# A change to a kernel

A Trainium2 kernel in raw Bass. Each change is traced through the code before it is run; then its result is given, and at the end why.

## The inputs

From the reference program:

~~~python
D_MODEL = 1024
BATCH = 1
SEQ = 512
DEPTH = 2
N_MIXERS = 2
N_A = (DEPTH + 1) // 2
N_B = DEPTH // 2
A_HEADS = 16
A_KV_HEADS = 4
A_GROUP = A_HEADS // A_KV_HEADS
A_HEAD_DIM = 64
A_QKV = A_HEADS * A_HEAD_DIM + 2 * A_KV_HEADS * A_HEAD_DIM
WINDOW = 128
BLK = 128
B_HEADS = 16
Q_LORA = 384
KV_LORA = 256
NOPE_DIM = 64
ROPE_DIM = 32
V_DIM = 64
B_IN = Q_LORA + KV_LORA + ROPE_DIM
ROPE_THETA = 10000.0
D_FF = int(math.ceil(8 * D_MODEL / 3 / 256) * 256)
EPS = 1e-6
NEG = -1e30
kernel_name = "hybrid_swa_sink_alibi_mla_swiglu_encoder"
_drawn_inputs = setup_inputs
def setup_inputs(seed: int = 0) -> dict:
    key = jax.random.key(seed)
    ks = jax.random.split(key, 20)
    def w(k, shape, fan_in):
        return jax.random.normal(k, shape, jnp.float32) * (fan_in ** -0.5)
    def gain(k, shape):
        return 1.0 + 0.02 * jax.random.normal(k, shape, jnp.float32)
    x = jax.random.normal(ks[0], (BATCH, SEQ, D_MODEL), jnp.float32)
    offset = jax.random.randint(ks[1], (BATCH, 1), 0, 1024, dtype=jnp.int32)
    positions = offset + jnp.arange(SEQ, dtype=jnp.int32)[None, :]
    return {
        "x": x,
        "positions": positions,
        "norm_mix": gain(ks[2], (DEPTH, D_MODEL)),
        "norm_ffn": gain(ks[3], (DEPTH, D_MODEL)),
        "a_w_qkv": w(ks[4], (N_A, D_MODEL, A_QKV), D_MODEL),
        "a_sink": 0.5 * jax.random.normal(ks[5], (N_A, A_HEADS), jnp.float32),
        "a_w_o": w(ks[6], (N_A, A_HEADS * A_HEAD_DIM, D_MODEL), A_HEADS * A_HEAD_DIM),
        "b_w_in": w(ks[7], (N_B, D_MODEL, B_IN), D_MODEL),
        "b_g_q": gain(ks[8], (N_B, Q_LORA)),
        "b_g_kv": gain(ks[9], (N_B, KV_LORA)),
        "b_w_uq": w(ks[10], (N_B, Q_LORA, B_HEADS * (NOPE_DIM + ROPE_DIM)), Q_LORA),
        "b_w_ukv": w(ks[11], (N_B, KV_LORA, B_HEADS * (NOPE_DIM + V_DIM)), KV_LORA),
        "b_w_o": w(ks[12], (N_B, B_HEADS * V_DIM, D_MODEL), B_HEADS * V_DIM),
        "ffn_w_gu": w(ks[13], (DEPTH, D_MODEL, 2 * D_FF), D_MODEL),
        "ffn_w_down": w(ks[14], (DEPTH, D_FF, D_MODEL), D_FF),
        "final_norm": gain(ks[15], (D_MODEL,)),
    }
def setup_inputs(seed=0):
    import zlib
    import numpy as np
    out = dict(_drawn_inputs(seed))
    spreads = {}
    factors = {'norm_mix': 5.948,
     'norm_ffn': 2.866,
     'a_sink': 5.193,
     'b_g_q': 8.0,
     'b_g_kv': 8.0,
     'final_norm': 2.86}
    for name, (base, spread) in spreads.items():
        noise = np.random.default_rng([zlib.crc32(name.encode()), seed]).standard_normal(out[name].shape)
        drawn = base * np.exp(spread * noise) if base else spread * noise
        out[name] = __import__('jax').numpy.asarray(drawn.astype(out[name].dtype))
    for name, factor in factors.items():
        out[name] = (out[name] * factor).astype(out[name].dtype)
    return out
~~~

## The kernel

This version passes the check below. Parts that the changes do not touch are left out, as marked.

~~~python
from contextlib import ExitStack
import numpy as np
import concourse.bass as bass
from concourse import mybir
F32 = mybir.dt.float32
F32R = mybir.dt.float32r
I32 = mybir.dt.int32
ALU = mybir.AluOpType
ACT = mybir.ActivationFunctionType
AX_X = mybir.AxisListType.X
P = 128
D = 1024
KD = D // P
T = 512
NT = T // P
HEADS = 16
GROUPS = 4
HG = HEADS // GROUPS
HD = 64
WINDOW = 128
QL, KVL, ROPE, NOPE = 384, 256, 32, 64
# ... lines 22 to 28 left out
SLOT = HALF * P
# ... lines 30 to 38 left out
W_COLS = KD * P
# ... lines 40 to 53 left out
A_SCORE_BANKS = (0, 1, 2, 7)
# ... lines 55 to 78 left out
def two_pi_parts():
    rest, parts = 2.0 * np.pi, []
    for _ in range(4):
        m, e = np.frexp(rest)
        part = float(np.ldexp(np.floor(m * 2048.0), int(e) - 11))
# ... lines 84 to 86 left out
def build(nc, x, positions, norm_mix, norm_ffn, a_w_qkv, a_sink, a_w_o, b_w_in, b_g_q, b_g_kv,
          b_w_uq, b_w_ukv, b_w_o, ffn_w_gu, ffn_w_down, final_norm, out):
    ctx = ExitStack()
    with ctx:
# ... lines 91 to 97 left out
            t, place["at"] = tile_at(name, shape, dtype, place["at"])
            return t
        def region(start, specs):
            tiles, at = [], start
            for name, shape, dtype in specs:
                t, at = tile_at(name, shape, dtype, at)
                tiles.append(t)
            return tiles
        h = tile("h", [P, KD, T])
        x_hi = tile("x_hi", [P, KD, T], F32R)
        x_lo = tile("x_lo", [P, KD, T], F32R)
# ... lines 109 to 112 left out
        scratch = place["at"]
        place["at"] += scratch_size
        w_raw = [tile(f"w_raw{s}", [P, SLOT]) for s in range(2)]
        w_hi = [tile(f"w_hi{s}", [P, SLOT], F32R) for s in range(2)]
        w_lo = [tile(f"w_lo{s}", [P, SLOT], F32R) for s in range(2)]
        ident = tile("ident", [P, P])
        ones = tile("ones", [P, 2])
        rs_t = tile("rs_t", [P, T])
        rs_n = tile("rs_n", [P, 8])
        ms_n = tile("ms_n", [P, 3, 8])
        gains = tile("gains", [P, 4, KD, 1])
        g_q = tile("g_q", [P, QL // P])
        g_kv = tile("g_kv", [P, KVL // P])
        minus_sink = tile("minus_sink", [P, HEADS])
        q_gain = tile("q_gain", [P, HEADS // 2])
        sink_in = tile("sink_in", [P, HEADS])
        stat = tile("stat", [P, 3, 8])
        sums_n = tile("sums_n", [P, 8])
        lat_stat = tile("lat_stat", [P, 4, 8])
        q_scale = tile("q_scale", [P, NT])
        cos_n = tile("cos_n", [P, NT, ROPE])
# ... lines 134 to 139 stand in the diff
            region(scratch, [
                ("q_tmp", [P, 2, T], F32), ("aq_hi", [P, 2, 2, T], F32R), ("aq_lo", [P, 2, 2, T], F32R),
                ("ks_hi", [P, 2, T], F32R), ("ks_lo", [P, 2, T], F32R),
                ("kx_hi", [P, 2, T], F32R), ("kx_lo", [P, 2, T], F32R),
                ("s_a", [P, 2, HG, SA], F32),
                ("apt_hi", [P, 2, 3, T], F32R), ("apt_lo", [P, 2, 3, T], F32R),
                ("av", [P, NT, GROUPS, 2 * HD], F32R), ("oa_tmp", [P, 2 * P], F32), ("oa_sum", [P, 2 * P], F32),
                ("spare_hi", [P, W_COLS], F32R), ("spare_lo", [P, W_COLS], F32R)])
        near = [tile_at(f"near{qb}", [P, 3 * P], F32, scratch + scratch_size + qb * 4 * SLOT + 4 * W_COLS)[0]
                for qb in range(NT)]
        (k_f,) = region(scratch + 36 * 1024, [("k_f", [P, 2, T], F32)])
        q_raw0, q_raw1, q_hi0, q_hi1, q_lo0, q_lo1 = region(scratch + 49184, [
# ... lines 152 to 154 left out
        q01_raw, q01_hi, q01_lo = (q_raw0, q_raw1), (q_hi0, q_hi1), (q_lo0, q_lo1)
        pos_k, pos_q, dist_i = region(ot_start + 16 * 1024, [
            ("pos_k", [P, T], I32), ("pos_q", [P, NT], I32), ("dist_i", [P, NT, 3 * P], I32)])
# ... lines 158 to 167 left out
        bq_hi, bq_lo, bk_hi, bk_lo = region(x_start, [
            ("bq_hi", [P, HG, T], F32R), ("bq_lo", [P, HG, T], F32R),
            ("bk_hi", [P, HG, T], F32R), ("bk_lo", [P, HG, T], F32R)])
        cq_hi, cq_lo, ckv_hi, ckv_lo, q_n, bv, o_tmp, o_sum, s_b, bpt_hi, bpt_lo, rope_a = region(scratch, [
            ("cq_hi", [P, QL // P, T], F32R), ("cq_lo", [P, QL // P, T], F32R),
            ("ckv_hi", [P, KVL // P, T], F32R), ("ckv_lo", [P, KVL // P, T], F32R),
            ("q_n", [P, NT, HG * QK], F32),
            ("bv", [P, NT, HG, 2 * HD], F32R), ("o_tmp", [P, T], F32), ("o_sum", [P, T], F32),
            ("s_b", [P, 2, HG, T], F32),
            ("bpt_hi", [P, 2, NT, T], F32R), ("bpt_lo", [P, 2, NT, T], F32R),
            ("rope_a", [P, T], F32)])
        krope_t = ss1
        rope_b = rs_t
        lat, lat_sq = region(scratch + 54 * 1024, [("lat", [P, NT, B_IN], F32), ("lat_sq", [P, QL], F32)])
        banks = [ctx.enter_context(nc.psum_tensor(f"bank{i}", [P, T], F32)) for i in range(8)]
        lat_banks = [banks[b] for b in (0, 1, 2, 3, 4, 5, 2, 5)]
        first_q_banks = [banks[b] for b in (0, 6, 7, 1)]
        def sem(name):
# ... lines 186 to 191 stand in the diff
        oa_read = sem("oa_read")
        oa_rounded = sem("oa_rounded")
        q01_in = [sem("q0_in"), sem("q1_in")]
        q01_hi_ready = sem("q01_hi_ready")
        q01_ready = sem("q01_ready")
        q01_used = sem("q01_used")
        k_f_ready = sem("k_f_ready")
        k_hi_half = sem("k_hi_half")
        k_lo_half = sem("k_lo_half")
# ... lines 201 to 208 left out
        w_ready = sem("w_ready")
        w_used = sem("w_used")
# ... lines 211 to 220 left out
        pt_done = sem("pt_done")
        pt_hi_ready = sem("pt_hi_ready")
        pt_free = sem("pt_free")
        s_done = sem("s_done")
        o_done = sem("o_done")
        o_hi_ready = sem("o_hi_ready")
        o_free = sem("o_free")
        o_read = sem("o_read")
        o_rounded = sem("o_rounded")
# ... lines 230 to 235 stand in the diff
        ss_ready = sem("ss_ready")
        st_done = sem("st_done")
        ms_ready = sem("ms_ready")
        rms_n = sem("rms_n")
        rs_step = sem("rs_step")
        rs_n_ready = sem("rs_n_ready")
# ... lines 242 to 280 left out
        def f(ap):
            return ap.bitcast(F32)
        third_block = {C_WOA: (spare_hi[:], spare_lo[:]),
                       C_WOB: tuple(t[:].rearrange("p k t -> p (k t)")[:, 0:W_COLS] for t in (cq_hi, cq_lo))}
        def raw_part(s, cols, kv):
            w = w_raw[s][:, 0:cols]
            return w if not kv else w.rearrange("p (b c d) -> p b c d", c=2, d=HD)
        def split_part(w, s, cols, kv):
            w = w[s][:, 0:cols]
            return w if not kv else w.rearrange("p (c b d) -> p b c d", c=2, d=HD)
# ... lines 291 to 296 left out
        K_ORDER = [6, 7, 4, 5, 0, 1, 2, 3]
        LAST = KD - 1
        T_HALVES = (slice(0, T // 2), slice(T // 2, T))
        OUT_HALVES = (slice(0, D // 2), slice(D // 2, D))
        LAST_BANKS, LAST_TURNS = (7, 6), (4, 2)
        late_sums = (banks[0][:, 0:4], banks[1][:, 0:4])
        K_HALVES = ((slice(W_COLS // 2, W_COLS), slice(0, W_COLS // 2)),
# ... lines 304 to 310 stand in the diff
        norms = [
            Norm(0, 0, None, None, (None, None), sums_n[:], O_NORM0),
            Norm(1, 2, proj_free, U_WOA, later, banks[4][:, 0:8], O_NORM1),
            Norm(2, 1, proj_free, U_DOWN0, later, banks[0][:, 0:8], None),
            Norm(3, 3, proj_free, U_WOB, later, banks[4][:, 0:8], O_NORM3),
            Norm(4, None, proj_free, U_DOWN1, later, banks[5][:, 0:8], None)]
        qkv_v = a_w_qkv[0].rearrange("(k p) (j n) -> p k j n", p=P, n=P)
        v_v = a_w_qkv[0].rearrange("(k p) n -> p k n", p=P)
# ... lines 319 to 323 left out
        ukv_v = b_w_ukv[0].rearrange("(k p) (g n) -> p k g n", p=P, n=HG * 2 * HD)
        block = ctx.enter_context(nc.Block())
        @block.sync
        def _(sp):
            def load(c2, s, src, cols):
                if not (isinstance(c2, int) and c2 == 0):
                    wait(sp, w_ready, 2 * c2 + s - 1)
# ... lines 331 to 344 stand in the diff
            with nc.allow_non_contiguous_dma(reason="positions by partition"):
                sp.dma_start(pos_q[:], positions[0].rearrange("(t p) -> p t", p=P)).then_inc(near_in, 16)
            sp.dma_start(sink_in[:], a_sink[0].partition_broadcast(P)).then_inc(near_in, 16)
            for s in range(2):
                load(C_V // 2, s, v_v[:, 4 * s:4 * s + 4, (HEADS + GROUPS) * HD:], GROUPS * HD)
            for i, g in enumerate((norm_mix[1], norm_ffn[0], norm_ffn[1])):
                load_gain(i + 1, g, small_in)
            with nc.allow_non_contiguous_dma(reason="gains by partition"):
                sp.dma_start(g_q[:], b_g_q[0].rearrange("(k p) -> p k", p=P)).then_inc(small_in, 16)
                sp.dma_start(g_kv[:], b_g_kv[0].rearrange("(k p) -> p k", p=P)).then_inc(small_in, 16)
            sp.wait_ge(ks_ready, 2)
            for src, dst in ((ks_hi, kx_hi), (ks_lo, kx_lo)):
                for half in range(2):
                    there, here = slice((1 - half) * HD, (2 - half) * HD), slice(half * HD, (half + 1) * HD)
                    sp.dma_start(f(dst[there, :, :]), f(src[here, :, :])).then_inc(kx_in, 16)
            for g in range(1, GROUPS):
                for s in range(2):
                    load(C_Q // 2 + g - 1, s, qkv_v[:, :, 2 * g + s, :], P)
# ... lines 363 to 377 left out
            sp.wait_ge(w_used, C_WOA + 1)
            with nc.allow_non_contiguous_dma(reason="positions by partition"):
                sp.dma_start(pos_r[:], positions[0].rearrange("(t p) -> p t", p=P)).then_inc(pos_in, 16)
# ... lines 381 to 387 left out
            sp.wait_ge(w_used, C_WOB + 1)
# ... lines 389 to 392 left out
            for t in range(2):
                sp.wait_ge(out_ready[t], 1)
                sp.dma_start(ov[:, t, :], out_n[:, t, :]).then_inc(out_sent, 16)
            for piece, cols in enumerate(OUT_HALVES):
                for t in (2, 3):
                    sp.wait_ge(out_ready[t % 2], 2 + piece)
                    sp.dma_start(ov[:, t, cols], out_n[:, t, cols]).then_inc(out_sent, 16)
            sp.wait_ge(out_sent, 16 * (2 + 4))
        @block.gpsimd
        def _(pool):
            def w_split_hi(c2, s, cols, kv=False):
                wait(pool, w_in[s], 16 * c2 + 16)
                if not (isinstance(c2, int) and c2 == 0):
                    wait(pool, w_used, 2 * c2 + s - 1)
# ... lines 407 to 417 left out
            pool.memset(sums_n[:], 1.0).then_inc(ss_ready, KD)
            pool.memset(ident[:], 0.0).then_inc(pool_consts, 1)
            pool.wait_ge(pool_consts, 1)
            pool.affine_select(out=ident[:], in_=ident[:], compare_op=ALU.not_equal, fill=1.0, base=0,
                               pattern=[[-1, P]], channel_multiplier=1).then_inc(pool_consts, 1)
            for s in range(2):
                pool.wait_ge(w_in[s], 16)
# ... lines 425 to 431 stand in the diff
                k0, nk = A_KB[qb]
                pool.tensor_tensor(dist_i[:, qb, 0:nk * P], pos_k[:, k0 * P:(k0 + nk) * P],
                                   pos_q[:, qb:qb + 1].to_broadcast([P, nk * P]), ALU.subtract).then_inc(near_p, 1)
            for s in range(2):
                w_split_hi(C_V // 2, s, 4 * GROUPS * HD)
# ... lines 437 to 454 left out
            def a_w_lo(c2, s):
                pool.wait_ge(w_hi_ready, 2 * c2 + s + 1)
                pool.wait_ge(w_ready, 2 * c2 + s)
                pool.tensor_tensor(w_lo[s][:, 0:W_COLS], w_raw[s][:, 0:W_COLS], f(w_hi[s][:, 0:W_COLS]), ALU.subtract)                     .then_inc(w_ready, 1)
# ... lines 459 to 467 left out
            def a_o_split(b):
# ... lines 469 to 472 left out
                pool.tensor_tensor(ot_lo_q[:, b // NT, :, b % NT, :], oa_sum_q, f(hi), ALU.subtract).then_inc(o_free, 1)
            def third_hi(c0):
# ... lines 475 to 477 left out
                if c0 == C_WOA:
                    pool.wait_ge(w_used, C_Q + 1)
# ... lines 480 to 542 left out
            def ffn_half(layer, half, n, next_cols):
                c2 = ((C_FFN0, C_FFN1)[layer] + half * C_HALF) // 2
                j0 = (2 * layer + half) * HALF
                def hidden(j, cols, first=False, second=False):
# ... lines 547 to 554 left out
                    pool.tensor_tensor(gate_s[:], gate_s[:], rs_t[:], ALU.mult).then_inc(silu_rs_ready, 1)
# ... lines 556 to 614 left out
            for hd in (2, 3):
                pool.wait_ge(krope_pool, hd - 1)
                pool.tensor_tensor(bk_lo[NOPE:QK, hd, :], krope_t[NOPE:QK, :], f(bk_hi[NOPE:QK, hd, :]),
                                   ALU.subtract).then_inc(krope_pool, 1)
# ... lines 619 to 628 left out
            def o_split(pair):
# ... lines 630 to 632 left out
                pool.tensor_tensor(ot_lo[:, pair, :], o_sum[:], f(ot_hi[:, pair, :]), ALU.subtract).then_inc(o_free, 1)
            def b_w_rest(g, s):
# ... lines 635 to 638 left out
                pool.wait_ge(w_ready, 2 * c2 + s)
                pool.tensor_tensor(split_part(w_lo, s, cols, kv), raw_part(s, cols, kv), f(split_part(w_hi, s, cols, kv)),
                                   ALU.subtract).then_inc(w_ready, 1)
# ... lines 642 to 707 left out
            pool.wait_ge(w_ready, C_WOB + 2)
            pool.tensor_tensor(lo, w_raw[0][:, 0:W_COLS], f(hi), ALU.subtract).then_inc(w_ready, 1)
            wo_phase(norms[3], C_WOB)
            ffn_half(1, 0, None, W_COLS)
            ffn_half(1, 1, norms[4], 0)
        @block.scalar
        def _(act):
            def split_x(n, m, b, src=None):
                src = h[:, m, :] if src is None else src
                wait(act, n.block_sem, n.block_base + m + 1)
                if n.gain is not None:
                    act.activation(x_hi[:, m, :], src, ACT.Copy, scale=gains[:, n.gain, m, :]) \
                        .then_inc(x_hi_ready, 1)
                if n.number or not isinstance(m, int):
                    wait(act, ss_ready, n.base + m - 1)
                act.activation(n.sq[:, b, :], src, ACT.Square).then_inc(sq_ready, 1)
# ... lines 724 to 765 stand in the diff
            act.activation(lat_stat[:, 0, 0:1], ones[:, 0:1], ACT.Exp)
            for m in range(2):
                act.wait_ge(k_f_ready, m + 1)
                act.activation(ks_hi[:, m, :], k_f[:, m, :], ACT.Copy).then_inc(kp_hi_ready, GROUPS)
            def a_q_hi(m):
                act.wait_ge(q_tmp_ready, m + 1)
                if m >= 4:
                    act.wait_ge(s_done, 16 * (m // 2 - 1))
                act.activation(aq_hi[:, m // 2 % 2, m % 2, :], q_tmp[:, m % 2, :], ACT.Copy).then_inc(q_hi_ready, 1)
            def a_v_hi(t):
                if t < NT - 1:
                    act.wait_ge(v_done, t + 1)
                else:
                    act.wait_ge(w_used, C_V + 2)
                bank = banks[6 - t % 2][:, t // 2 * GROUPS * HD:(t // 2 + 1) * GROUPS * HD]
                act.activation(av[:, t, :, 0:HD], bank.rearrange("p (g d) -> p g d", g=GROUPS), ACT.Copy,
                               scale=rs_n[:, 2 * t:2 * t + 1]).then_inc(v_hi_ready, 1)
# ... lines 783 to 790 left out
            def a_pt_hi(b, i):
                unit = a_unit(b, i)
                act.wait_ge(pt_done, unit + 1)
                if i == 0 and b >= 2:
                    act.wait_ge(o_done, b - 1)
                act.activation(apt_hi[:, b % 2, i, :], banks[3 + unit % 2][:], ACT.Copy).then_inc(pt_hi_ready, 1)
            def a_w_hi(c2, s):
                act.wait_ge(w_in[s], 16 * c2 + 16)
                act.wait_ge(w_used, 2 * c2 + s - 1)
                act.wait_ge(w_hi_ready, 2 * c2 + s)
                act.activation(w_hi[s][:, 0:W_COLS], w_raw[s][:, 0:W_COLS], ACT.Copy).then_inc(w_hi_ready, 1)
            def a_o_shift(b):
# ... lines 803 to 806 left out
                act.activation(oa_tmp[HD:P, :], banks[5][0:HD, 2 * P:4 * P], ACT.Copy).then_inc(o_hi_ready, 1)
            oa_sum_q = oa_sum[:].rearrange("p (a q) -> p a q", a=2)
            def a_o_hi(b):
                act.wait_ge(oa_read, b + 1)
                act.activation(ot_hi_q[:, b // NT, :, b % NT, :], oa_sum_q, ACT.Copy).then_inc(oa_rounded, 1)
# ... lines 812 to 882 left out
            def ffn_half(layer, half, n):
                u0 = (U_FFN0, U_FFN1)[layer] + half * C_HALF
                j0 = (2 * layer + half) * HALF
                def hidden(j, gates):
# ... lines 887 to 889 left out
                    act.activation(f_hi[:, j, :], hid[:], ACT.Copy).then_inc(f_hi_ready, 1)
# ... lines 891 to 900 left out
            act.activation(half_sin[:], ang[:], ACT.Sin, scale=0.5).then_inc(tab_a, 1)
            act.activation(sin_n[:, :, 16:32], ang[:], ACT.Sin).then_inc(tab_a, 1)
            ffn_half(0, 1, norms[2])
            def lat_copy(t):
                if t < NT - 1:
                    act.wait_ge(lat_done, t + 1)
                else:
                    act.wait_ge(w_used, C_LAT + 4)
                act.activation(lat[:, t, 0:QL], banks[2 * t][:, 0:QL], ACT.Copy).then_inc(lat_q_ready, 1)
            def lat_square(t):
# ... lines 911 to 913 left out
                act.activation(lat_sq[:], lat[:, t, 0:QL], ACT.Square, scale=QL ** -0.5,
                               accum_out=lat_stat[:, 0, t:t + 1]).then_inc(lsq_ready, 1)
            def b_pt_hi(unit, src, dst, scale):
                wait(act, pt_done, unit + 1)
                act.activation(dst, src, ACT.Copy, scale=scale).then_inc(pt_hi_ready, 1)
# ... lines 919 to 934 left out
            act.activation(lat_stat[:, 1, :], lat_stat[:, 0, :], ACT.Sqrt).then_inc(lrms_ready, 1)
# ... lines 936 to 938 left out
            def b_q_out(g, t):
                if t == 0 and g:
                    act.wait_ge(pt_done, T_B + B_Q[g - 1][3] + 1)
                u = B_PROJ_Q[g][t]
                act.wait_ge(proj_done, u + 1)
                src = banks[6 + u % 2] if g else first_q_banks[t]
                act.activation(q_n[:, t, :], src[:, 0:HG * QK], ACT.Copy,
                               scale=q_scale[:, t:t + 1]).then_inc(q_out_ready, 1)
# ... lines 947 to 952 left out
            def b_q_hi(g, hd):
                u = T_B + B_Q[g][hd]
                act.wait_ge(pt_done, u + 1)
                act.activation(bq_hi[0:QK, hd, :], banks[3 + u % 2][0:QK, :], ACT.Copy).then_inc(pt_hi_ready, 1)
# ... lines 957 to 971 left out
            act.activation(krope_t[NOPE:QK, :], banks[0][0:ROPE, :], ACT.Copy).then_inc(krope_copied, 1)
            b_q_out(0, NT - 1)
            act.wait_ge(krope_copied, 1)
            act.activation(bk_hi[NOPE:QK, 0, :], krope_t[NOPE:QK, :], ACT.Copy).then_inc(krope_hi, 1)
            def krope_copy(hd):
                act.activation(bk_hi[NOPE:QK, hd, :], krope_t[NOPE:QK, :], ACT.Copy).then_inc(krope_hi, 1)
            def expo(hd, qb):
                u = HG * hd + qb
                if hd >= 2 and qb == 0:
                    act.wait_ge(pt_done, T_B + B_T[hd - 2][3] + 1)
# ... lines 982 to 984 left out
            def pt_hi(hd, i):
                u = T_B + B_T[hd][i]
                act.wait_ge(pt_done, u + 1)
                act.activation(bpt_hi[:, hd % 2, i, :], banks[3 + u % 2][:], ACT.Copy).then_inc(pt_hi_ready, 1)
            def o_shift(hd):
# ... lines 990 to 993 left out
                act.activation(o_tmp[here, :], banks[5][there, :], ACT.Copy).then_inc(o_hi_ready, 1)
            def o_hi(pair):
                act.wait_ge(o_read, 2 * pair + 2)
                act.activation(ot_hi[:, pair, :], o_sum[:], ACT.Copy).then_inc(o_rounded, 1)
# ... lines 998 to 1123 left out
            for half in range(2):
                cols = T_HALVES[half]
                act.wait_ge(proj_free, U_DOWN1 + LAST + half + 1)
                act.wait_ge(ss_ready, norms[4].base + LAST - 1)
                act.activation(norms[4].sq[:, 1, cols], h_fin[:, 1, cols], ACT.Square).then_inc(sq_ready, 1)
# ... lines 1129 to 1138 left out
        def _(pe):
            def product(o, lh, ll, rh, rl, start, stop, mark=False):
                first = pe.matmul(o, ll, rh, start=start, stop=False)
                if mark:
                    first.then_inc(w_used, 1)
# ... lines 1144 to 1147 left out
            def project(c2, s, unit, unit_base, src_hi, src_lo, blocks=KD, ready=None):
                pe.wait_ge(w_ready, 2 * c2 + s + 1)
# ... lines 1150 to 1157 left out
                last.then_inc(w_used, 1)
            def wo_part(c0, u0, s, ks, mark=False):
                if ks[0] == 0:
                    pe.wait_ge(w_ready, c0 + s + 1)
                    pe.wait_ge(proj_free, u0 + s - 1)
                if ks[-1] < KD - 1:
                    pe.wait_ge(o_free, O_B + ks[-1] + 1)
                for k in ks:
                    wh, wl = w_block(s, P, k)
                    last = product(banks[6 + s][:], wh, wl, ot_hi[:, k, :], ot_lo[:, k, :], k == 0, k == KD - 1,
                                   mark and k == ks[0])
                if ks[-1] == KD - 1:
                    last.then_inc(w_used, 1)
# ... lines 1171 to 1176 left out
            def spread(n):
                pe.wait_ge(rs_n_ready, n.number + 1)
                if n.o_index:
                    pe.wait_ge(o_free, n.o_index)
                for t in range(NT):
                    last = pe.transpose(banks[5][:, t * P:(t + 1) * P],
# ... lines 1183 to 1244 stand in the diff
                    pe.wait_ge(proj_free, 1)
                if t == 1:
                    pe.wait_ge(o_free, O_NORM0 + 1)
                if t >= 2:
                    pe.wait_ge(v_ready, t - 1)
                cols = GROUPS * HD
                for k in range(KD):
                    if t == 0 and k % 4 == 0:
                        pe.wait_ge(w_ready, C_V + k // 4 + 1)
                    wh, wl = w_block(k // 4, cols, k % 4)
                    at = slice(t * P, (t + 1) * P)
                    last = product(banks[6 - t % 2][:, t // 2 * cols:(t // 2 + 1) * cols], x_hi[:, k, at], x_lo[:, k, at],
# ... lines 1257 to 1259 left out
                else:
                    last.then_inc(w_used, 2)
            def a_scores(b, i):
                g, n = divmod(b, NT)
                k0, nk = a_keys(b)
                if b == 0:
# ... lines 1266 to 1272 stand in the diff
                    pe.wait_ge(q_ready, 2 * g + i + 1)
                for k_low, q_low in ((False, True), (True, False), (False, False)):
                    for odd in range(2):
                        rows = slice(odd * HD, (odd + 1) * HD)
                        q = (aq_lo if q_low else aq_hi)[rows, g % 2, i, n * P:(n + 1) * P]
                        here = odd == g % 2
                        kt = (ks_lo if here else kx_lo) if k_low else (ks_hi if here else kx_hi)
                        ins = pe.matmul(banks[A_SCORE_BANKS[2 * i + odd]][:, 0:nk * P], q,
                                        kt[rows, g // 2, k0 * P:(k0 + nk) * P],
                                        start=q_low, stop=not (k_low or q_low))
                        if not (k_low or q_low):
                            ins.then_inc(s_done, 1)
            def a_turn(b, i):
# ... lines 1286 to 1295 left out
                last.then_inc(pt_done, 1)
# ... lines 1297 to 1310 left out
            def a_q_step(m, k):
                c = C_Q + m - 2
                if k == 0:
                    pe.wait_ge(w_ready, c + 1)
# ... lines 1315 to 1322 left out
                if k == KD - 1:
                    last.then_inc(w_used, 1)
            def a_wo_step(m, k):
                if k == 0:
                    pe.wait_ge(w_ready, C_WOA + m + 1)
                    if m == 0:
                        pe.wait_ge(q_tmp_ready, HEADS // 2)
# ... lines 1330 to 1404 left out
            def wo_phase(c0, u0, o_count, early):
# ... lines 1406 to 1410 left out
                pe.wait_ge(w_ready, c0 + 3)
# ... lines 1412 to 1416 left out
                third(range(early, KD)).then_inc(w_used, 1)
# ... lines 1418 to 1421 left out
            def ffn_half(layer, half, n, fin=None):
# ... lines 1423 to 1425 left out
                if n is not None:
                    def part(c, bank, blocks):
                        if blocks[0] == 0:
                            pe.wait_ge(w_ready, 2 * c2 + c + 1)
                            pe.wait_ge(proj_free, u0 if bank >= 6 else u0 - 1)
                        for k in blocks:
                            pe.wait_ge(x_ready, n.base + k + 1)
# ... lines 1433 to 1438 left out
                    part(0, 0, [KD - 1]).then_inc(w_used, 1)
                    sum_partitions(n)
                    part(1, 1, [KD - 3, KD - 2, KD - 1]).then_inc(w_used, 1)
                    part(2, 6, range(KD // 2))
                    spread(n)
                    part(2, 6, range(KD // 2, KD)).then_inc(w_used, 1)
                    part(3, 7, range(KD)).then_inc(w_used, 1)
# ... lines 1446 to 1455 left out
                def turn(m0, s):
# ... lines 1457 to 1460 left out
                    last.then_inc(pt_done, 1)
# ... lines 1462 to 1474 left out
            def last_pair(c2, down, turn):
# ... lines 1476 to 1486 left out
                def late(half):
# ... lines 1488 to 1494 left out
                    last.then_inc(pt_done, 1)
                    if half == 0:
                        pe.wait_ge(ss_ready, norms[4].base + KD)
# ... lines 1498 to 1632 left out
            def transposes(hd, i, mark=False):
# ... lines 1634 to 1642 left out
                last.then_inc(pt_done, 1)
            def values(hd, i, mark=False):
# ... lines 1645 to 1654 left out
                if mark:
                    first.then_inc(w_used, 1)
# ... lines 1657 to 1819 left out
        def _(dve):
            def w_split_lo(c2, s, cols, kv=False):
                wait(dve, w_hi_ready, 2 * c2 + s + 1)
                dve.tensor_tensor(split_part(w_lo, s, cols, kv), raw_part(s, cols, kv), f(split_part(w_hi, s, cols, kv)),
                                  ALU.subtract) \
                    .then_inc(w_ready, 1)
            def w_half_lo(c2, s, cols, part, kv=False):
                if part == 0:
                    wait(dve, w_hi_ready, 2 * c2 + s + 1)
                    at = slice(0, cols // 2)
                else:
                    at = slice(cols // 2, cols)
# ... lines 1832 to 1836 left out
                ins = dve.tensor_tensor(lo, raw, f(hi), ALU.subtract)
                if part:
                    ins.then_inc(w_ready, 1)
            def split_x_lo(n, m):
                wait(dve, x_hi_ready, n.base + m + 1)
                dve.scalar_tensor_tensor(x_lo[:, m, :], h[:, m, :], gains[:, n.gain, m, :], f(x_hi[:, m, :]),
                                         ALU.mult, ALU.subtract).then_inc(x_ready, 1)
            steps = [0]
            def rs_stepped(ins):
                steps[0] += 1
                ins.then_inc(rs_step, 1)
                dve.wait_ge(rs_step, steps[0])
            def mean_square(n):
                if n.number:
                    dve.wait_ge(st_done, n.number)
                else:
                    dve.wait_ge(x_sq_ready, NT)
                dve.tensor_scalar(ms_n[:, 0, :], n.sums, 1.0 / D, EPS, ALU.mult, ALU.add).then_inc(ms_ready, 1)
            def invert_n(n):
                if n.number:
                    mean_square(n)
# ... lines 1858 to 1863 left out
            def take_rs_t(n):
                dve.wait_ge(rs_spread, {0: 1, 1: 2, 3: 3}[n.number])
                dve.tensor_copy(rs_t[:], banks[5][:]).then_inc(o_free, 1)
                dve.wait_ge(o_free, n.o_index + 1)
            dve.memset(ones[:], 1.0).then_inc(vec_consts, 1)
# ... lines 1869 to 1911 stand in the diff
                dve.wait_ge(near_p, qb + 1)
                view = near[qb][:, 0:nk * P]
                dve.tensor_copy(view, dist_i[:, qb, 0:nk * P]).then_inc(near_v, 1)
                dve.wait_ge(near_v, 2 * qb + 1)
                dve.scalar_tensor_tensor(view, view, -1.0, view, ALU.mult, ALU.min).then_inc(near_v, 1)
            near_distance(0)
            for m in range(2):
                dve.wait_ge(k_f_ready, m + 1)
                dve.wait_ge(kp_hi_ready, GROUPS * (m + 1))
                dve.tensor_tensor(ks_lo[:, m, :], k_f[:, m, :], f(ks_hi[:, m, :]), ALU.subtract).then_inc(ks_ready, 1)
# ... lines 1922 to 1924 left out
            for s in range(2):
                w_split_lo(C_V // 2, s, 4 * GROUPS * HD)
            def a_q_out(m):
                if m < 2:
                    dve.wait_ge(q01_used, m + 1)
                else:
                    dve.wait_ge(w_used, C_Q + m - 1)
# ... lines 1932 to 1959 left out
            def a_pt_lo(b, i):
                unit = a_unit(b, i)
                dve.wait_ge(pt_hi_ready, unit - T_A + 1)
                dve.tensor_tensor(apt_lo[:, b % 2, i, :], banks[3 + unit % 2][:], f(apt_hi[:, b % 2, i, :]),
                                  ALU.subtract).then_inc(pt_free, 1)
# ... lines 1965 to 1971 left out
            def a_o_lo(b):
                dve.wait_ge(oa_rounded, b + 1)
                dve.tensor_tensor(ot_lo_q[:, b // NT, :, b % NT, :], oa_sum_q, f(ot_hi_q[:, b // NT, :, b % NT, :]),
                                  ALU.subtract).then_inc(o_free, 1)
# ... lines 1976 to 1993 left out
            dve.tensor_tensor(spare_lo[:], w_raw[0][:, 0:W_COLS], f(spare_hi[:]), ALU.subtract).then_inc(w_ready, 1)
# ... lines 1995 to 2053 left out
            dve.wait_ge(w_ready, C_WOA + 2)
# ... lines 2055 to 2060 left out
            dve.tensor_tensor(lo, w_raw[0][:, 0:W_COLS], f(hi), ALU.subtract).then_inc(w_ready, 1)
# ... lines 2062 to 2067 left out
            def add_to_h(c, bank_s, m, used, dst=None):
                wait(dve, w_used, used)
# ... lines 2070 to 2085 left out
            def ffn_half(layer, half, n, next_cols, mid=None):
                c2 = ((C_FFN0, C_FFN1)[layer] + half * C_HALF) // 2
                j0 = (2 * layer + half) * HALF
                def hidden(j, cols, first=False, second=False):
# ... lines 2090 to 2095 left out
                    def gate(j, bank):
                        wait(dve, w_used, 2 * c2 + 2 * j + 1)
                        if not (isinstance(j, int) and j0 + j == 0):
                            wait(dve, silu_ready, j0 + j)
                        dve.tensor_tensor(gate_t[:], banks[bank][:], rs_t[:], ALU.mult).then_inc(proj_free, 1)
# ... lines 2101 to 2107 left out
                    wait(dve, w_used, 2 * c2 + 2 * j + 2)
# ... lines 2109 to 2113 left out
                    dve.tensor_tensor(f_lo[:, j, :], hid[:], f(f_hi[:, j, :]), ALU.subtract).then_inc(f_ready, 1)
# ... lines 2115 to 2121 left out
                def turned(m, s):
                    wait(dve, pt_done, T_FIN + m + 1)
# ... lines 2124 to 2127 left out
                def pair(i, cols):
                    for s in range(2):
                        m = 2 * i + s
                        if final and not (isinstance(i, int) and i == 0):
                            wait(dve, pt_done, T_FIN + m - 1)
# ... lines 2133 to 2304 left out
            def b_k_lo(g, i):
                bank = banks[6 + B_PROJ_K[g][i] % 2]
                for b in range(2):
                    dve.wait_ge(kp_hi_ready, 2 * GROUPS + 4 * g + 2 * i + b + 1)
                    ins = dve.tensor_tensor(bk_lo[0:NOPE, 2 * i + b, :], bank[b * HD:(b + 1) * HD, :],
# ... lines 2310 to 2528 left out
~~~

## The check

Each version is built for the chip and then run in the instruction-level simulator with its race detector on. The run must end, and the outputs must be finite and agree with the reference within bounds. A version can fail by a data race, a semaphore race, a deadlock, NaN or inf, wrong values, a read of memory that it has not written, or a refusal by the build. The simulator fills memory that was never written with NaN and refuses most reads of bytes that still belong to an earlier tile.

## Change 1, to the kernel above

~~~diff
--- before.py
+++ after.py
@@ -134,6 +134,7 @@
         sin_n = tile("sin_n", [P, NT, ROPE])
         x_start = ot_start - 2 * 4 * KD * T
         (x_n,) = region(ot_start, [("x_n", [P, NT, D], F32)])
+        (gain_rows,) = region(scratch, [("gain_rows", [KD, P], F32)])
         (x_sq,) = region(scratch + 4 * 1024, [("x_sq", [P, NT, D], F32)])
         (q_tmp, aq_hi, aq_lo, ks_hi, ks_lo, kx_hi, kx_lo, s_a, apt_hi, apt_lo, av, oa_tmp, oa_sum,
          spare_hi, spare_lo) = \
@@ -186,6 +187,8 @@
             return ctx.enter_context(nc.semaphore(name))
         x_in = [sem(f"x_in{i}") for i in range(NT)]
         gain_in = sem("gain_in")
+        gain_turned = sem("gain_turned")
+        gain_ready = sem("gain_ready")
         small_in = sem("small_in")
         pos_in = sem("pos_in")
         near_in = sem("near_in")
@@ -230,6 +233,8 @@
         x_sq_ready = sem("x_sq_ready")
         h_act = sem("h_act")
         h_dve = sem("h_dve")
+        half_hi = sem("half_hi")
+        half_lo = sem("half_lo")
         x_hi_ready = sem("x_hi_ready")
         x_ready = sem("x_ready")
         sq_ready = sem("sq_ready")
@@ -304,7 +309,14 @@
                     (slice(0, W_COLS // 2), slice(W_COLS // 2, W_COLS)))
         K_ROUNDS = ((slice(W_COLS // 2, W_COLS * 3 // 4), slice(W_COLS * 3 // 4, W_COLS), slice(0, W_COLS // 2)),
                     K_HALVES[1])
-        X_ORDER = [2, 0, 1, 3, 4, 5, 6, 7]
+        X_BANKS = ((0, 1, 2, 3), (4, 5, 2, 3))
+        K_BANKS = ((6, 7), (0, 1))
+        def x_part(half, pos):
+            k = K_ORDER[pos]
+            return k, banks[X_BANKS[half][pos // 2]][:, k % 2 * (T // 2):(k % 2 + 1) * (T // 2)]
+        def x_pair(half, j):
+            k = K_ORDER[2 * j]
+            return slice(k, k + 2), banks[X_BANKS[half][j]][:].rearrange("p (c n) -> p c n", c=2)
         later = (sq1, ss1)
         U_DOWN0 = U_FFN0 + C_HALF + 2 * HALF
         U_DOWN1 = U_FFN1 + C_HALF + 2 * HALF
@@ -331,14 +343,13 @@
                 dst = w_raw[s][:, 0:src.shape[1] * cols].rearrange("p (k n) -> p k n", n=cols)
                 sp.dma_start(dst, src).then_inc(w_in[s], 16)
             xv = x[0].rearrange("(t p) d -> p t d", p=P)
-            for t in range(NT):
-                sp.dma_start(x_n[:, t, :], xv[:, t, :]).then_inc(x_in[t], 16)
+            for half in range(2):
+                for t in (2 * half, 2 * half + 1):
+                    sp.dma_start(x_n[:, t, :], xv[:, t, :]).then_inc(x_in[t], 16)
+                load(0, half, v_v[:, 4 - 4 * half:8 - 4 * half, HEADS * HD:(HEADS + GROUPS) * HD], GROUPS * HD)
             def load_gain(i, g, landed):
                 with nc.allow_non_contiguous_dma(reason="gains by partition"):
                     sp.dma_start(gains[:, i, :, 0], g.rearrange("(k p) -> p k", p=P)).then_inc(landed, 16)
-            load_gain(0, norm_mix[0], gain_in)
-            for s in range(2):
-                load(0, s, v_v[:, 4 - 4 * s:8 - 4 * s, HEADS * HD:(HEADS + GROUPS) * HD], GROUPS * HD)
             for i in range(2):
                 sp.dma_start(q01_raw[i][:].rearrange("p (k n) -> p k n", n=P), qkv_v[:, :, i, :]).then_inc(q01_in[i], 16)
             sp.dma_start(pos_k[:], positions[0].partition_broadcast(P)).then_inc(near_in, 16)
@@ -425,7 +436,15 @@
                 for half in K_ROUNDS[s]:
                     pool.tensor_scalar(w_hi[s][:, half], w_raw[s][:, half], 1.0, 1.0, ALU.mult, ALU.mult) \
                         .then_inc(k_hi_half, 1)
+                for part in range(2):
+                    pool.wait_ge(k_hi_half, 2 + 2 * s + part)
+                    half = K_HALVES[s][part]
+                    pool.tensor_tensor(w_lo[s][:, half], w_raw[s][:, half], f(w_hi[s][:, half]), ALU.subtract) \
+                        .then_inc(w_ready if part else k_lo_half, 1)
             pool.nop().then_inc(w_hi_ready, 2)
+            for i in range(2):
+                pool.wait_ge(q01_in[i], 16)
+                pool.tensor_scalar(q01_hi[i][:], q01_raw[i][:], 1.0, 1.0, ALU.mult, ALU.mult).then_inc(q01_hi_ready, 1)
             pool.wait_ge(near_in, 3 * 16)
             pool.wait_ge(rs_n_ready, 1)
             for qb in range(NT):
@@ -724,42 +743,39 @@
             def rms(n):
                 act.wait_ge(ms_ready, n.number + 1)
                 act.activation(ms_n[:, 1, :], ms_n[:, 0, :], ACT.Sqrt).then_inc(rms_n, 1)
+            act.dma_start(gain_rows[:], norm_mix[0].rearrange("(k p) -> k p", p=P)).then_inc(gain_in, 16)
             act.wait_ge(ss_ready, KD)
             def x_square(t):
                 act.wait_ge(x_in[t], 16)
                 act.activation(x_sq[:, t, :], x_n[:, t, :], ACT.Square, accum_out=sums_n[:, 2 * t:2 * t + 1]) \
                     .then_inc(x_sq_ready, 1)
-            def x_high(pos):
-                k = K_ORDER[pos]
-                if pos < 2:
-                    act.wait_ge(h_dve, pos + 1)
-                    src = h[:, k, :]
-                else:
-                    act.wait_ge(pt_done, pos + 1)
-                    src = banks[k][:]
-                act.activation(x_hi[:, k, :], src, ACT.Copy, scale=gains[:, 0, k, :]).then_inc(x_hi_ready, 1)
-            def take_h(m):
-                act.wait_ge(x_ready, X_ORDER.index(K_ORDER.index(m)) + 1)
-                act.activation(h[:, m, :], banks[m][:], ACT.Copy).then_inc(h_act, 1)
-            def q01_high(i):
-                act.wait_ge(q01_in[i], 16)
-                act.activation(q01_hi[i][:], q01_raw[i][:], ACT.Copy).then_inc(q01_hi_ready, 1)
+            def x_high(half, pos):
+                act.wait_ge(pt_done, 4 * half + pos // 2 + 1)
+                k, src = x_part(half, pos)
+                act.activation(x_hi[:, k, T_HALVES[half]], src, ACT.Copy, scale=gains[:, 0, k, :]).then_inc(half_hi, 1)
+            def take_h(half, j):
+                act.wait_ge(half_lo, 8 * half + 2 * j + 2)
+                ks, src = x_pair(half, j)
+                act.activation(h[:, ks, T_HALVES[half]], src, ACT.Copy).then_inc(h_act, 1)
+            act.activation(lat_stat[:, 0, 1:2], sums_n[:, 1:2], ACT.Square)
             x_square(0)
+            act.wait_ge(gain_ready, 1)
+            for pos in range(KD):
+                x_high(0, pos)
             x_square(1)
+            x_high(1, 0)
+            x_high(1, 1)
+            take_h(0, 2)
+            take_h(0, 3)
+            for pos in range(2, KD):
+                x_high(1, pos)
+            act.nop().then_inc(x_hi_ready, KD)
+            take_h(1, 1)
             x_square(2)
-            act.wait_ge(gain_in, 16)
-            for pos in X_ORDER:
-                x_high(pos)
+            take_h(1, 2)
+            take_h(1, 3)
             x_square(3)
-            q01_high(0)
-            take_h(5)
-            take_h(4)
-            take_h(3)
-            q01_high(1)
             rms(norms[0])
-            take_h(0)
-            take_h(1)
-            take_h(2)
             act.wait_ge(x_sq_ready, NT)
             act.nop().then_inc(sq_ready, KD)
             act.wait_ge(vec_consts, 1)
@@ -1183,62 +1199,103 @@
                                         rs_n[:, 2 * t:2 * t + 1].to_broadcast([P, P]), ident[:])
                 last.then_inc(rs_spread, 1)
             pe.wait_ge(pool_consts, 2)
-            def k_pair(pos, w_low, x_low):
+            def x_turn(t, j):
+                for k in K_ORDER[2 * j:2 * j + 2]:
+                    at = k % 2 * (T // 2) + t % 2 * P
+                    last = pe.transpose(banks[X_BANKS[t // 2][j]][:, at:at + P], x_n[:, t, k * P:(k + 1) * P], ident[:])
+                if t % 2:
+                    last.then_inc(pt_done, 1)
+            def k_high(half, pos):
+                pe.wait_ge(half_hi, 8 * half + pos + 1)
+                pe.wait_ge(k_hi_half, (1, 2, 3, 3, 4, 4, 5, 5)[pos])
+                for s in range(2):
+                    if half == 1 and pos == 0:
+                        pe.wait_ge(h_dve, s + 1)
+                    k_step(half, pos, s, w_hi, x_hi, pos == 0, False)
+            def k_x_low(half, pos):
+                pe.wait_ge(half_lo, 8 * half + pos + 1)
+                for s in range(2):
+                    k_step(half, pos, s, w_hi, x_lo, False, False)
+            def k_w_low(half, pos):
+                if pos % 4 < 2:
+                    pe.wait_ge(k_lo_half, pos // 4 + 1)
+                else:
+                    pe.wait_ge(w_ready, pos // 4 + 1)
+                for s in range(2):
+                    last = k_step(half, pos, s, w_lo, x_hi, False, pos == KD - 1)
+                    if half == 1 and pos == KD - 1:
+                        last.then_inc(w_used, 1)
+            def k_step(half, pos, s, w, xs, start, stop):
                 k = K_ORDER[pos]
-                if w_low:
-                    if pos < KD // 2:
-                        pe.wait_ge(*((k_lo_half, 1) if pos < 2 else (w_ready, 1)))
-                    else:
-                        pe.wait_ge(*((k_lo_half, 2) if pos < 6 else (w_ready, 2)))
-                elif x_low:
-                    pe.wait_ge(x_ready, X_ORDER.index(pos) + 1)
-                else:
-                    pe.wait_ge(x_hi_ready, X_ORDER.index(pos) + 1)
-                    pe.wait_ge(k_hi_half, (1, 2, 3, 3, 4, 4, 5, 5)[pos])
-                w = (w_lo if w_low else w_hi)[pos // 4]
-                x = (x_lo if x_low else x_hi)[:, k, :]
-                for s in range(2):
-                    if pos == 0 and not (w_low or x_low):
-                        pe.wait_ge(h_dve, s + 1)
-                    at = k % 4 * GROUPS * HD + s * P
-                    last = pe.matmul(banks[6 + s][:], w[:, at:at + P], x, start=pos == 0 and not (w_low or x_low),
-                                     stop=pos == KD - 1 and w_low)
-                    if pos == KD - 1 and w_low:
-                        last.then_inc(w_used, 1)
-            for t in range(NT):
-                pe.wait_ge(x_in[t], 16)
-                for m in K_ORDER:
-                    last = pe.transpose(banks[m][:, t * P:(t + 1) * P], x_n[:, t, m * P:(m + 1) * P], ident[:])
-                    if t == NT - 1:
-                        last.then_inc(pt_done, 1)
-            pe.wait_ge(h_dve, 1)
-            for i in range(6):
+                at = k % 4 * GROUPS * HD + s * P
+                return pe.matmul(banks[K_BANKS[half][s]][:, 0:T // 2], w[pos // 4][:, at:at + P], xs[:, k, T_HALVES[half]],
+                                 start=start, stop=stop)
+            for i in range(8):
                 pe.matmul(banks[6][:, 0:P], ident[:], ident[:], start=True, stop=True)
-            k_pair(0, False, False)
-            k_pair(1, False, False)
-            k_pair(0, False, True)
-            k_pair(2, False, False)
-            k_pair(1, False, True)
-            k_pair(3, False, False)
-            k_pair(2, False, True)
-            k_pair(3, False, True)
-            for pos in range(KD // 2):
-                k_pair(pos, True, False)
-            for pos in range(KD // 2, KD):
-                k_pair(pos, False, False)
-                k_pair(pos, False, True)
-            for pos in range(KD // 2, KD):
-                k_pair(pos, True, False)
+            pe.wait_ge(x_in[0], 16)
+            for j in range(4):
+                x_turn(0, j)
+            pe.wait_ge(gain_in, 16)
+            pe.transpose(banks[5][:, 0:KD], gain_rows[:], ident[0:KD, 0:KD]).then_inc(gain_turned, 1)
+            pe.wait_ge(x_in[1], 16)
+            for j in range(4):
+                x_turn(1, j)
+            for pos in range(4):
+                k_high(0, pos)
+            k_x_low(0, 0)
+            k_x_low(0, 1)
+            pe.wait_ge(x_in[2], 16)
+            x_turn(2, 0)
+            pe.wait_ge(gain_ready, 1)
+            x_turn(2, 1)
+            k_w_low(0, 0)
+            k_w_low(0, 1)
+            pe.wait_ge(x_in[3], 16)
+            x_turn(3, 0)
+            x_turn(3, 1)
+            k_x_low(0, 2)
+            k_x_low(0, 3)
+            k_w_low(0, 2)
+            k_w_low(0, 3)
+            k_high(1, 0)
+            k_high(1, 1)
+            k_high(0, 4)
+            k_high(0, 5)
+            k_x_low(0, 4)
+            k_x_low(0, 5)
             pe.wait_ge(h_act, 1)
-            spread(norms[0])
+            x_turn(2, 2)
+            x_turn(3, 2)
+            k_high(0, 6)
+            k_high(0, 7)
+            pe.wait_ge(h_act, 2)
+            x_turn(2, 3)
+            x_turn(3, 3)
+            k_x_low(0, 6)
+            k_x_low(0, 7)
+            for pos in range(4, KD):
+                k_w_low(0, pos)
+            k_x_low(1, 0)
+            k_x_low(1, 1)
+            k_w_low(1, 0)
+            k_w_low(1, 1)
+            for pos in range(2, KD, 2):
+                k_high(1, pos)
+                k_high(1, pos + 1)
+                k_x_low(1, pos)
+                k_x_low(1, pos + 1)
+                k_w_low(1, pos)
+                k_w_low(1, pos + 1)
             pe.wait_ge(vec_consts, 1)
-            pe.wait_ge(h_act, 3)
             for i in range(2):
                 pe.wait_ge(q01_ready, i + 1)
+                pe.wait_ge(*((h_act, 5), (h_dve, 3))[i])
                 for k in range(KD):
                     at = slice(k * P, (k + 1) * P)
                     last = product(banks[3 + i][:], q01_hi[i][:, at], q01_lo[i][:, at], x_hi[:, k, :], x_lo[:, k, :],
                                    k == 0, k == KD - 1)
+                    if i == 0 and k == 3:
+                        spread(norms[0])
                 last.then_inc(q01_used, 1)
             def a_v(t):
                 if t == 0:
@@ -1266,7 +1323,7 @@
                     pe.wait_ge(ks_ready, 2)
                     pe.wait_ge(kx_in, 4 * 16)
                     pe.wait_ge(proj_free, 2)
-                    pe.wait_ge(h_act, KD - 2)
+                    pe.wait_ge(h_act, 5)
                 else:
                     pe.wait_ge(a_read, 4 * (b - 1) + 2 * i + 2)
                 if n == 0:
@@ -1869,43 +1926,45 @@
             for i in range(HEADS):
                 dve.memset(q_gain[i % 2 * HD:(i % 2 + 1) * HD, i // 2:i // 2 + 1], HD ** -0.5 / SLOPES[i]) \
                     .then_inc(q_gain_ready, 1)
-            def x_low(pos):
-                m = K_ORDER[pos]
-                dve.wait_ge(x_hi_ready, X_ORDER.index(pos) + 1)
-                if pos < 2:
-                    dve.wait_ge(h_dve, pos + 1)
-                src = h[:, m, :] if pos < 2 else banks[m][:]
-                dve.scalar_tensor_tensor(x_lo[:, m, :], src, gains[:, 0, m, :], f(x_hi[:, m, :]),
-                                         ALU.mult, ALU.subtract).then_inc(x_ready, 1)
-            def k_low(s, part):
-                dve.wait_ge(k_hi_half, 2 + 2 * s + part)
-                half = K_HALVES[s][part]
-                dve.tensor_tensor(w_lo[s][:, half], w_raw[s][:, half], f(w_hi[s][:, half]), ALU.subtract) \
-                    .then_inc(w_ready if part else k_lo_half, 1)
+            def x_low(half, pos):
+                dve.wait_ge(half_hi, 8 * half + pos // 2 * 2 + 2)
+                k, src = x_part(half, pos)
+                dve.scalar_tensor_tensor(x_lo[:, k, T_HALVES[half]], src, gains[:, 0, k, :], f(x_hi[:, k, T_HALVES[half]]),
+                                         ALU.mult, ALU.subtract).then_inc(half_lo, 1)
+            def take_h(half, j):
+                ks, src = x_pair(half, j)
+                dve.tensor_copy(h[:, ks, T_HALVES[half]], src).then_inc(h_dve, 1)
             def q01_low(i):
                 dve.wait_ge(q01_hi_ready, i + 1)
                 dve.tensor_tensor(q01_lo[i][:], q01_raw[i][:], f(q01_hi[i][:]), ALU.subtract).then_inc(q01_ready, 1)
-            for pos in range(2):
-                dve.wait_ge(pt_done, pos + 1)
-                dve.tensor_copy(h[:, K_ORDER[pos], :], banks[K_ORDER[pos]][:]).then_inc(h_dve, 1)
-            dve.wait_ge(gain_in, 16)
-            for pos in X_ORDER[:4]:
-                x_low(pos)
-            k_low(0, 0)
-            k_low(0, 1)
-            for pos in X_ORDER[4:]:
-                x_low(pos)
-            mean_square(norms[0])
-            k_low(1, 0)
-            k_low(1, 1)
+            dve.wait_ge(gain_turned, 1)
+            dve.tensor_copy(gains[:, 0, :, 0], banks[5][:, 0:KD]).then_inc(gain_ready, 1)
+            dve.wait_ge(gain_ready, 1)
+            x_low(0, 0)
+            x_low(0, 1)
+            take_h(0, 0)
+            x_low(0, 2)
+            x_low(0, 3)
+            take_h(0, 1)
+            for pos in range(4, KD):
+                x_low(0, pos)
+            x_low(1, 0)
+            x_low(1, 1)
+            take_h(1, 0)
+            for pos in range(2, KD):
+                x_low(1, pos)
+            dve.nop().then_inc(x_ready, KD)
             dve.nop().then_inc(pt_free, KD)
             q01_low(0)
+            q01_low(1)
+            mean_square(norms[0])
             invert_n(norms[0])
-            q01_low(1)
             take_rs_t(norms[0])
             for m in range(2):
                 dve.wait_ge(w_used, m + 1)
-                dve.tensor_tensor(k_f[:, m, :], banks[6 + m][:], rs_t[:], ALU.mult).then_inc(k_f_ready, 1)
+                for half, cols in enumerate(T_HALVES):
+                    ins = dve.tensor_tensor(k_f[:, m, cols], banks[K_BANKS[half][m]][:, 0:T // 2], rs_t[:, cols], ALU.mult)
+                ins.then_inc(k_f_ready, 1)
             dve.nop().then_inc(proj_free, 2)
             def near_distance(qb):
                 nk = A_KB[qb][1]
~~~

### Trace

1. The hunks, in order.
- `gain_rows` [8,128] is new at `scratch`, 512 bytes a partition, below `x_sq` at +4 KiB.
- New semaphores: `gain_turned`, `gain_ready`, `half_hi`, `half_lo`.
- `X_BANKS`, `K_BANKS`, `x_part`, `x_pair` replace `X_ORDER`.
- SP: x loads interleave with the K weight loads; `load_gain(0, ...)` goes.
- Pool takes over the `w_lo` halves and `q01_hi`.
- ACT: `gain_rows` DMA, `x_high` and `take_h` per half, a Square into `lat_stat[:, 0, 1:2]`, a nop on `x_hi_ready`.
- PE: `x_turn`, gain transpose into bank 5, K products per half, `spread` moved inside the q01 product.
- `a_scores` waits `h_act` 5.
- DVE: gain copy, `x_low`, `take_h`, a nop on `x_ready`, `k_f` in halves.

2. Gain path. The ACT DMA increments `gain_in` by 16, PE waits 16 and transposes [8,128] into `banks[5][:, 0:KD]`, fp32. DVE waits `gain_turned`, writes `gains[:, 0, :, 0]`; gains[p,k] = norm_mix[k*128+p], as before. ACT and DVE both wait `gain_ready` 1. `x_turn(2, 1)` writes bank 5 after `pe.wait_ge(gain_ready, 1)`. Closed.

3. Pool weight split. `K_ROUNDS[0]` has 3 pieces, `K_ROUNDS[1]` has 2, so `k_hi_half` runs 1..3, then 4, 5. For s=0 part 0, cols 512:1024 need pieces 1 and 2, wait 2; part 1 needs 3, wait 3. For s=1: waits 4 and 5. In `k_high`, pos 0 is k=6, at=512, piece 1; pos 1 at=768, piece 2; pos 2, 3 piece 3; pos 4, 5 cols 0:512, count 4; pos 6, 7 count 5. `k_w_low` waits `k_lo_half` 1, `w_ready` 1, `k_lo_half` 2, `w_ready` 2 in the same pattern. All counts agree.

4. `pt_done`. Only odd t increments: t=1 gives 1..4 (banks 0..3), `x_turn(3, j)` gives 5..8 (banks 4, 5, 2, 3). Total 8, as before. `x_high(half, pos)` waits 4*half + pos//2 + 1: (0,0) waits 1, (0,7) waits 4, (1,0) waits 5, (1,7) waits 8. The Trainium skill, PSUM — Partial Sum Buffer, states that matmuls complete in program order, so the increment on the last transpose covers the bank.

5. ACT against DVE on one bank. `x_low` waits `half_hi` 8*half + pos//2*2 + 2, both ACT reads of that bank. ACT `take_h(0,2)` waits `half_lo` 6, (0,3) 8, (1,1) 12, (1,2) 14, (1,3) 16: both DVE reads done. No overlap.

6. Bank reuse on PE. `x_turn(2,2)` into bank 2 follows `h_act` 1 (`take_h(0,2)`); `x_turn(2,3)` into bank 3 follows `h_act` 2. `k_high(1,0)` writes banks 0 and 1 after `h_dve` 1 and 2. The q01 product into bank 3 waits `h_act` 5, into bank 4 waits `h_dve` 3. `spread` writes bank 5, read by `take_h(1,1)` (`h_act` 3), covered by the wait for 5. `start=True` of half 1 touches banks 0 and 1 only, so the open groups in banks 6 and 7 keep their bits.

7. Deadlock? ACT `x_high(1,0)` needs `pt_done` 5; PE reaches `x_turn(3,0)` after `half_hi` 4, `half_lo` 2, `k_lo_half` 1, all produced earlier. `k_high(1,1)` needs `half_hi` 10, ahead of ACT's `take_h(0,2)`, which needs `half_lo` 6 from DVE alone. `x_high(1,2)` needs `pt_done` 6, already given; (1,4) needs 7, after `h_act` 1; (1,6) needs 8, after `h_act` 2. `spread` needs `rs_n_ready` 1: DVE `mean_square` waits `x_sq_ready` 4, ACT `rms` follows `x_square(3)`. `q01_low` needs Pool's `q01_hi_ready`, given before Pool's `rs_n_ready` wait. No cycle appears.

8. `k_f`. For m=0 DVE waits `w_used` 1, on the last matmul of half 1, s=0, into bank 0; bank 6 finished earlier in PE order. m=1 waits 2. The two halves write disjoint columns; only the second increments, and the Trainium skill, PSUM — Partial Sum Buffer, gives the DVE queue as strict FIFO. Reads cover columns 0:256, all written.

9. The nops. `act.nop().then_inc(x_hi_ready, KD)` follows `x_high(1,7)` with no wait on `half_hi` 16; `dve.nop().then_inc(x_ready, KD)` follows `x_low(1,7)` likewise. A nop does not mark completion. Does any reader rely on these? PE's K products read each part of `x_hi` and `x_lo` after its own `half_hi` or `half_lo` count, and the q01 and later products come after `half_hi` 16 and `half_lo` 16. Later waits ask for `n.base + m + 1` with base 8 or more, which needs a real increment from norm 1, much later in the chain. The nops only keep counts; no wait has a value of 8 or less in the printed lines.

10. The new Square: `act.activation(lat_stat[:, 0, 1:2], sums_n[:, 1:2], ACT.Square)`. It reads `sums_n` column 1, written by `pool.memset(sums_n[:], 1.0).then_inc(ss_ready, KD)`, behind `act.wait_ge(ss_ready, KD)`. `x_square` accumulates into columns 0, 2, 4, 6, never column 1. The read closes.

11. Its write has no increment. The next writer of `lat_stat[:, 0, 1:2]` is `lat_square(1)` through `accum_out`, in layer 1. Between them lie many ACT increments and ACT waits that depend on them, such as `half_hi`, then `half_lo`, then `act.wait_ge(half_lo, ...)`. The same PSUM page of the Trainium skill gives ScalarE as strict FIFO, so later completions follow it. An initialiser of `lat_stat` on another engine is not among the printed lines; the lines after `vec_consts` are shown with none, the Pool lines 407 to 417 are left out.

12. Removed waits. `pe.wait_ge(h_dve, 1)` before the warm-up guarded a DVE read of bank 6; nothing reads bank 6 early now. ACT `take_h(0..2)` after `rms` went. `a_scores` writes banks 0, 1, 2, 7: `proj_free` 2 sits on a nop after `k_f`, but `ks_ready` 2 follows `dve.wait_ge(k_f_ready, 2)`, which covers the reads of banks 0, 1, 7; `h_act` 5 covers bank 2. `a_v` writes bank 6 behind `proj_free` 1 on that nop, the K weights' successor `w_ready` C_V+1 coming from DVE `w_split_lo` after the `k_f_ready` waits; bank 5 waits `o_free`.

13. Aliases. `gain_rows` overlaps `q_tmp`, which DVE writes after `gain_turned`. `q01_raw` at scratch+49184 lies past `x_sq` (4096 to 20480) and `k_f` (36864 to 40960). `dist_i` at `ot_start` + 16 KiB lies past `x_n` (16384 bytes). Later ACT reads of `h` written by DVE `take_h` come at norm 1, behind `proj_free`. The SP `load(0, half, ...)` takes no wait for c2=0. Pool writes F32R `q01_hi` by `tensor_scalar` and `w_lo` by `tensor_tensor`, SBUF only, legal for Pool.

14. Weighing. Counts, banks and waits all close, and no fault is certain. The riskiest new access is the PE reuse of banks 0 and 1 for the half-1 K groups, closed by `pe.wait_ge(h_dve, s + 1)`; next are the two nop increments without a preceding wait and the unsignalled Square into `lat_stat`. The forecast is a pass.

Verdict before the run: it passes the check (chance of passing: 72 in 100).

### Result

The version passed the check. It also gave the right result on a Trainium2 chip.

## Why change 1 passed

A near version failed with a data race:

~~~text
PsumBankConflict: PSUM bank conflict (core 0): DVE READ(bank0) and the earlier Activation READ(bank0) both use PSUM bank 0, partitions 0-31, and nothing orders them: the earlier instruction is Activation instruction #5 and engine DVE is only synchronized with Activation instructions through #4.
Prior Instruction I-1652 : ACT Activation wait:S[pt_done]>=1 out=[dt.float32r@x_hi_50_set+3584:[[4096, 128], [1, 256]]] in=[dt.float32@bank0_set+256:[[512, 128], [1, 256]], 0, dt.float32@gains_65_set+7:[[32, 128], [1, 1]], 0] func=ActivationFunctionType.Copy  update:S[half_hi]++1
[cut]
~~~

From that version to this one:

~~~diff
--- before.py
+++ after.py
@@ -1928,5 +1928,5 @@
                     .then_inc(q_gain_ready, 1)
             def x_low(half, pos):
-                dve.wait_ge(half_hi, 8 * half + pos + 1)
+                dve.wait_ge(half_hi, 8 * half + pos // 2 * 2 + 2)
                 k, src = x_part(half, pos)
                 dve.scalar_tensor_tensor(x_lo[:, k, T_HALVES[half]], src, gains[:, 0, k, :], f(x_hi[:, k, T_HALVES[half]]),
~~~

The change puts two k blocks in one PSUM bank: `x_part` gives columns `k % 2 * (T // 2)` onward of `banks[X_BANKS[half][pos // 2]]`. ACT reads both blocks in `x_high`, and DVE reads both in `x_low`, so the bank is the place where two engines could meet.

The rule comes from the Trainium skill, PSUM — Partial Sum Buffer: two engines on one bank and quadrant collide, read against read included, even at disjoint columns. The message applies the same rule.

The line that keeps it right is `dve.wait_ge(half_hi, 8 * half + pos // 2 * 2 + 2)`. For pos 0 and pos 1 of half 0 it asks for 2, so both ACT reads of bank 0 are complete.

The near version waited `8 * half + pos + 1`, which is 1 for `x_low(0, 0)`. That covers only `x_high(0, 0)`, k=6, columns 0:256. The prior instruction I-1652 reads `bank0_set+256` and writes `x_hi_50_set+3584`; 3584 = 7 × 512, so it is k=7, `x_high(0, 1)`. The DVE instruction is cut from the message; of the early DVE reads of bank 0, `x_low(0, 0)`, `x_low(0, 1)` and `take_h(0, 0)`, only `x_low(0, 0)` comes before a wait for 2, so it is that one. The message's "through #4" against "#5" is that one missing increment. The near version on a chip: not run.

The trace in hindsight. The forecast was right. Step 5 decided it, reading the `half_hi` wait as covering both ACT reads of the bank; its counts 6, 8, 12, 14, 16 recount correctly. Step 14 ranked the PE reuse of banks 0 and 1 riskiest, while the near version broke at step 5's wait.

No step's conclusion is provably false. Step 13 places `dist_i` at `ot_start` + 16 KiB, but `pos_k` starts there and `dist_i` follows it, so it still lies past `x_n`.

Steps 9 and 11 rested in part on left-out lines: another wait on `x_ready`, and other writers of `lat_stat`. Step 12 took `w_ready` C_V+1 without C_V printed. The pass settles, for the checker, the two nop increments and the unsignalled Square; the chip run gave the right result with them.

To carry over. When a change packs two blocks into one PSUM bank and quadrant that ACT and DVE both read, check that the second engine's wait counts all of the first engine's reads of that bank and quadrant, except those that themselves wait, directly or through another engine, for the second engine's read, and not only the read of the same columns.
